# A change to a kernel

A Trainium2 kernel in Tile for eight cores. Each change is traced through the code before it is run; then its result is given, and at the end why.

## The inputs

From the reference program:

~~~python
D_MODEL = 2048
BATCH = 1
SEQ = 256
DEPTH = 1
CTX_LEN = 256
GRID_W = 64
Q_BLOCK = 128
ROPE_THETA = 10000.0
EPS = 1e-6
ADA_CHUNKS = 6
A_HEADS = 16
A_KV_HEADS = 4
A_HEAD_DIM = 128
B_HEADS = 8
B_HEAD_DIM = 64
B_V_DIM = 2 * B_HEAD_DIM
A_Q = A_HEADS * A_HEAD_DIM
A_KV = A_KV_HEADS * A_HEAD_DIM
B_QK = B_HEADS * 2 * B_HEAD_DIM
B_V = B_HEADS * B_V_DIM
KV_WIDTH = 2 * A_KV + B_QK + B_V
IN_WIDTH = KV_WIDTH + A_Q + B_QK + 2 * D_MODEL
D_FF = -(-8 * D_MODEL // (3 * 256)) * 256
kernel_name = "hybrid_gqa_diffattn_prefix_dit_block"
_drawn_inputs = setup_float32
def setup_float32(seed: int = 0) -> dict:
    key = jax.random.key(0)
    ks = jax.random.split(key, 24)
    f32 = jnp.float32
    L = DEPTH
    def w(k, shape, fan_in, s=1.0):
        return jax.random.normal(k, shape, f32) * (s * fan_in ** -0.5)
    def gain(k, shape):
        return 1.0 + 0.05 * jax.random.normal(k, shape, f32)
    return {
        'x': jax.random.normal(ks[0], (BATCH, SEQ, D_MODEL), f32),
        'c': jax.random.normal(ks[1], (BATCH, D_MODEL), f32),
        'ctx': jax.random.normal(ks[2], (BATCH, CTX_LEN, D_MODEL), f32),
        'c_ctx': jax.random.normal(ks[3], (D_MODEL,), f32),
        'w_ada': w(ks[4], (L, D_MODEL, ADA_CHUNKS * D_MODEL), D_MODEL, 0.5),
        'b_ada': 0.02 * jax.random.normal(ks[5], (L, ADA_CHUNKS * D_MODEL), f32),
        'norm1_g': gain(ks[6], (L, D_MODEL)),
        'w_in': w(ks[7], (L, D_MODEL, IN_WIDTH), D_MODEL),
        'q_norm_a': gain(ks[8], (L, A_HEAD_DIM)),
        'k_norm_a': gain(ks[9], (L, A_HEAD_DIM)),
        'q_norm_b': gain(ks[10], (L, B_HEAD_DIM)),
        'k_norm_b': gain(ks[11], (L, B_HEAD_DIM)),
        'lam_q1': 0.1 * jax.random.normal(ks[12], (L, B_HEAD_DIM), f32),
        'lam_k1': 0.1 * jax.random.normal(ks[13], (L, B_HEAD_DIM), f32),
        'lam_q2': 0.1 * jax.random.normal(ks[14], (L, B_HEAD_DIM), f32),
        'lam_k2': 0.1 * jax.random.normal(ks[15], (L, B_HEAD_DIM), f32),
        'subln_g': gain(ks[16], (L, B_V_DIM)),
        'w_br_a': w(ks[17], (L, A_Q, D_MODEL), A_Q),
        'w_br_b': w(ks[18], (L, B_V, D_MODEL), B_V),
        'w_out': w(ks[19], (L, D_MODEL, D_MODEL), D_MODEL),
        'norm2_g': gain(ks[20], (L, D_MODEL)),
        'w_ff_gate': w(ks[21], (L, D_MODEL, D_FF), D_MODEL),
        'w_ff_up': w(ks[22], (L, D_MODEL, D_FF), D_MODEL),
        'w_ff_down': w(ks[23], (L, D_FF, D_MODEL), D_FF),
    }
def setup_float32(seed=0):
    import zlib
    import numpy as np
    out = dict(_drawn_inputs(seed))
    spreads = {}
    factors = {'norm1_g': 8.0,
     'q_norm_a': 8.0,
     'k_norm_a': 8.0,
     'q_norm_b': 8.0,
     'k_norm_b': 8.0,
     'lam_q1': 8.0,
     'lam_k1': 4.166,
     'lam_q2': 64.0,
     'lam_k2': 8.0,
     'subln_g': 7.505,
     'norm2_g': 3.681}
    for name, (base, spread) in spreads.items():
        noise = np.random.default_rng([zlib.crc32(name.encode()), seed]).standard_normal(out[name].shape)
        drawn = base * np.exp(spread * noise) if base else spread * noise
        out[name] = __import__('jax').numpy.asarray(drawn.astype(out[name].dtype))
    for name, factor in factors.items():
        out[name] = (out[name] * factor).astype(out[name].dtype)
    return out
def setup_inputs():
    return {k: jnp.asarray(v).astype(jnp.bfloat16) for k, v in setup_float32(0).items()}
~~~

## The kernel

This version passes the check below. Parts that the changes do not touch are left out, as marked.

~~~python
import math
import numpy as np
import ml_dtypes
import concourse.bass as bass
from concourse.libnrt import PhysicalAddress, get_dma_mask_from_physical, logical_to_physical_core_id
from concourse import mybir
BF = mybir.dt.bfloat16
F32 = mybir.dt.float32
F16 = mybir.dt.float16
AF = mybir.ActivationFunctionType
ALU = mybir.AluOpType
AX = mybir.AxisListType
# ... lines 13 to 26 left out
def _rope_tables():
    def ang(hd):
        nf = hd // 4
        freqs = (10000.0 ** (-np.arange(nf, dtype=np.float32) / nf)).astype(np.float32)
        row = np.repeat(np.arange(4, dtype=np.float32), 64)
# ... lines 32 to 36 left out
def kernel(tc, ins, outs):
    nc = tc.nc
    V, A, P, T, S = nc.vector, nc.scalar, nc.gpsimd, nc.tensor, nc.sync
    SYNC = mybir.DependencyInfo(mybir.DependencyClass.Sync, mybir.DependencyReason.DATA)
    NOSYNC = mybir.DependencyInfo(mybir.DependencyClass.NoSync, mybir.DependencyReason.DATA)
    hist, limit, ordered = [], [LIMIT], []
    def wd(dst, src):
        d = S.dma_start(out=dst, in_=src)
        if len(hist) >= 8:
            tc.add_manual_dep(d.ins, hist[-limit[0]].ins.name, SYNC, reason="bound the loads in flight")
        if ordered:
            tc.add_manual_dep(d.ins, hist[-1].ins.name, NOSYNC, reason="the loads keep their order")
        hist.append(d)
# ... lines 50 to 52 left out
    own_d = nc.inline_tensor(np.repeat(np.eye(8, dtype=np.float32)[:, None, :], 128, axis=1), "own_const")
    rope_d = nc.inline_tensor(_rope_tables(), "rope_const")
    with tc.sbuf_pool(name="cst", bufs=1) as cst, \
# ... lines 56 to 73 left out
        bufA = cst.tile([128, 4144], BF, name="bufA")
# ... lines 75 to 79 left out
        cg = bufA[:, 0:4096].bitcast(F16).rearrange("p (r k n) -> p r k n", r=8, k=16)
        xg = bufB[:].rearrange("p j r n -> p (j r n)").bitcast(F16).rearrange("p (r k n) -> p r k n", r=8, k=16)
        kvg = bufB[:].rearrange("p j r n -> p (j r n)").bitcast(F16).rearrange("p (r n) -> p r n", r=8)
        with tc.collective(replica_groups=GROUPS, shared_outs=[g1[:], gg[:], bufA[:], bufB[:], bufO[:]], sems=16) as cc:
            sem = list(cc.sems)
            def send(dst, src, pat="R p f -> S p R f", form="repeat", s=None):
                s = sem.pop(0) if s is None else s
                inc = cc.remote_dma_broadcast_einops(dst, src, remote_sem=s, **{form: pat})
                return lambda **k: cc.wait_inc(s, inc, acquire=[dst], **k)
            def bcast(*a, block=False, **k):
                send(*a, **k)(block_collective=block)
# ... lines 91 to 124 left out
            pid = S.partition_id()
            S.dma_start(out=xc[:, 0, :], in_=ins["x"][0, bass.ds(pid * 32, 32), :].rearrange("n (q d) -> (n q) d", q=4))
            bav = ins["b_ada"][0].rearrange("(c r j q) -> c r j q", c=6, r=8, j=2)
            wada = ins["w_ada"][0].rearrange("(k p) c -> p k c", p=128)
# ... lines 129 to 134 left out
            for j in range(2):
                S.dma_start(out=sv[50 + 6 * j:56 + 6 * j, :], in_=bav[:, bass.ds(pid, 1), j, :].rearrange("c r q -> (c r) q"))
            S.dma_start(out=sv[48:50, :], in_=ins["norm2_g"][0].rearrange("(r j q) -> r j q", r=8, j=2)[bass.ds(pid, 1), :, :].rearrange("r j q -> (r j) q"))
            wa[1] = load_ada(1)
            m1_done = []
            def ada_mv(w, ch, out2):
                for j in range(2):
# ... lines 142 to 145 left out
                    m1_done.append(e_)
            win = ins["w_in"][0].rearrange("(k p) c -> p k c", p=128)
# ... lines 148 to 157 left out
            def load_wi(segs, dst, width, parts, kk):
                ds = []
                for k0, n in parts:
                    w = slot()[:, 0:n * width].rearrange("p (k c) -> p k c", k=n)
                    for a in range(0, n, kk):
                        m = min(kk, n - a)
                        for o, w_, base, kind in segs:
                            ds.append(wd(w[:, a:a + m, o:o + w_], win[:, k0 + a:k0 + a + m, bass.ds(coff(base, kind), w_)]))
                    for k in range(n):
                        dst[k0 + k] = w[:, k, :]
                return ds
            EN = mybir.EngineType
            with tc.manual_schedule(engines={EN.PE, EN.DVE, EN.Activation, EN.Pool, EN.SP}):
# ... lines 171 to 175 left out
                A.dma_start(out=sv[0:16, :], in_=ins["c"][0].rearrange("(k p) -> k p", p=128))
                A.dma_start(out=sv[16:32, :], in_=ins["c_ctx"][:].rearrange("(k p) -> k p", p=128))
                A.dma_start(out=ident[:], in_=ident_d[:])
                A.dma_start(out=xc[:, 1, :], in_=ins["ctx"][0].rearrange("n (q d) -> (n q) d", q=4))
                A.activation(th[:, 0:1], mhalf[:, 0:1], AF.Tanh)
                P.dma_start(out=grp[:], in_=grp_d[:])
                P.dma_start(out=sv[32:48, :], in_=ins["norm1_g"][0].rearrange("(k p) -> k p", p=128))
                for nm, o, w_ in (('q_norm_a', 0, 128), ('k_norm_a', 128, 128), ('q_norm_b', 256, 64), ('k_norm_b', 320, 64), ('subln_g', 768, 128), ('lam_q1', 512, 64), ('lam_k1', 576, 64)):
                    P.dma_start(out=gv[:, o:o + w_], in_=ins[nm][:, :])
# ... lines 185 to 204 left out
                for i in range(2):
# ... lines 206 to 209 left out
                    if i == 0:
                        s0 = sem.pop(0)
                        inc0 = cc.remote_dma_broadcast_einops(xg.rearrange("p r k n -> p r (k n)"), xst[:, 0, :, :].rearrange("p k n -> p (k n)"),
                                                              remote_sem=s0, repeat="R p f -> S p R f")
                        for nm, o, w_ in (('lam_q2', 640, 64), ('lam_k2', 704, 64), ('k_norm_b', 384, 64)):
                            P.dma_start(out=gv[:, o:o + w_], in_=ins[nm][:, :])
# ... lines 216 to 220 left out
                inc0 += cc.remote_dma_broadcast_einops(g1[:].rearrange("p r a b c -> p r (a b c)"), m1[:].rearrange("p a b c -> p (a b c)"),
                                                       remote_sem=s0, repeat="R p f -> S p R f")
# ... lines 223 to 230 left out
                for d in dA[:4]:
                    tc.add_manual_dep(d.ins, m1_done[-1].ins.name, SYNC, reason="the first exchanges go ahead of the loads")
                cc.wait_inc(s0, inc0, acquire=[g1[:], bufB[:]])
# ... lines 234 to 248 left out
                tc.add_manual_dep(cc.last_trigger.ins, dA[2].ins.name, SYNC, reason="the first loads go ahead of the exchange of ctx")
                for d in mods:
                    tc.add_manual_dep(cc.last_trigger.ins, d.ins.name, SYNC, reason="the buffer of x is free when ctx has come")
# ... lines 252 to 257 left out
            S.dma_start(out=own[:], in_=own_d[:].rearrange("a p r -> p a r")[:, bass.ds(pid, 1), :].rearrange("p a r -> p (a r)"))
            wd(xo[:], ins["x"][0].rearrange("(t p) c -> p t c", p=128)[:, :, bass.ds(pid * 256, 256)])
# ... lines 260 to 264 left out
            wba = wload(ins["w_br_a"], 16, 4)
            wbb = wload(ins["w_br_b"], 8, 4)
# ... lines 267 to 270 left out
            ordered.append(1)
            wot = wload(ins["w_out"], 16, 2)
# ... lines 273 to 290 left out
                    mid()
                P.tensor_tensor(out=rr[:, 0:n], in0=ms[:, 0:n], in1=mhalf[:, 0:n], op=ALU.pow)
                return rr
            ad = cst.tile([128, 4, 2, 2], F32, name="ad")
            gm = cst.tile([128, 2], F32, name="gm")
            A2 = cst.tile([128, 2], F32, name="A2")
            xso0 = cst.tile([128, 256], BF, name="xso0")
            xso1 = cst.tile([128, 262], BF, name="xso1")
            xso = [xso0[:].rearrange("p (j c) -> p j c", j=2), xso1[:, 0:258].rearrange("p (j c) -> p j c", j=2)]
            xoT = cst.tile([128, 2, 256], BF, name="xoT")
            pB, pCB, mas = [], [], []
            bA = bufA[:, 0:4096].rearrange("p (t r h n) -> p t r h n", t=2, r=8, h=2)
            def steps():
                for l_ in (pB, pCB):
                    for _ in range(2):
                        l_.append(bankp("pb"))
                for k in range(16):
                    for rt in range(2):
                        T.matmul(pB[rt][:, 0:384], hT[:, k, 128 * rt:128 * rt + 128], wB[k][:, 0:384], start=(k == 0), stop=(k == 15))
                        yield 0.197
                for c in range(2):
                    for k in range(16):
                        for rt in range(2):
                            T.matmul(pCB[c][:, 128 * rt:128 * rt + 128], hcT[:, k, 128 * rt:128 * rt + 128], wB[k][:, 128 * c:128 * c + 128],
                                     start=(k == 0 and rt == 0), stop=(k == 15 and rt == 1))
                            yield 0.066
                for t in range(2):
                    for ab in range(2):
                        pg = bank("pg")
                        for j in range(2):
                            for k in range(16):
                                T.matmul(pg[:, 128 * j:128 * j + 128], wgt[ab][:, k, 128 * j:128 * j + 128], hT[:, k, 128 * t:128 * t + 128], start=(k == 0), stop=(k == 15))
                                if (j, k) != (1, 15):
                                    yield 0.066
                        A.activation(tg[:, ab, :, 128 * t:128 * t + 128], pg[:, 0:256].rearrange("p (j n) -> p j n", j=2), AF.Tanh, scale=0.5)
                        yield 0.066
                    yield from amerge(t)
            def amerge(t):
                pba = bank("pba")
                for j in range(2):
                    for r in range(8):
                        for hd in range(2):
                            T.matmul(pba[:, 128 * j:128 * j + 128], wba[:, 2 * r + hd, 128 * j:128 * j + 128], bA[:, t, r, hd, :],
                                     start=(r == 0 and hd == 0), stop=(r == 7 and hd == 1))
                            if (j, r, hd) != (1, 7, 1):
                                yield 0.066
                ma = f_tile(256, "ma")
                V.scalar_tensor_tensor(out=ma.rearrange("p (j n) -> p j n", j=2), in0=tg[:, 0, :, 128 * t:128 * t + 128], scalar=1.0,
                                       in1=pba[:, 0:256].rearrange("p (j n) -> p j n", j=2), op0=ALU.add, op1=ALU.mult)
                mas.append(ma)
                yield 0.066
            def x_cols():
                pxo = bankb("pxo")
                for j in range(2):
                    for t in range(2):
                        T.transpose(pxo[:, 256 * j + 128 * t:256 * j + 128 * t + 128], xo[:, t, 128 * j:128 * j + 128], ident[:])
                A.copy(xoT[:].rearrange("p a b -> p (a b)"), pxo[:, 0:512])
            onesh = cst.tile([128, 1], F16, name="onesh")
            scf = cst.tile([128, 16], F32, name="scf")
            gfin = gq[:].bitcast(F16).rearrange("p (a n) -> p a n", a=3)
            gfin4 = scr[:].rearrange("p t n -> p (t n)")[:, 0:384].bitcast(F16).rearrange("p (a n) -> p a n", a=3)
            def mv_acc(w, ks, acc, gfin=gfin, end=16):
                vks, pks = [k for k in range(end) if k % 3 != 1], range(1, end, 3)
                for k in ks:
                    if k % 3 == 1:
                        gt = acc[1] if k == 1 else sq2[:, k // 3 % 2, :]
                        A.activation(gt, w[:, k, :], AF.Copy, scale=scf[:, k:k + 1])
                        if k > 1:
                            P.tensor_tensor(out=gfin[:, 1, :] if k == pks[-1] else acc[1], in0=acc[1], in1=gt, op=ALU.add)
                        continue
                    a = 2 * ((k - (k + 1) // 3) % 2)
                    if k in (0, 2):
                        V.tensor_scalar(out=acc[a], in0=w[:, k, :], scalar1=scf[:, k:k + 1], scalar2=None, op0=ALU.mult)
                    else:
                        V.scalar_tensor_tensor(out=gfin[:, a, :] if k in vks[-2:] else acc[a], in0=w[:, k, :], scalar=scf[:, k:k + 1], in1=acc[a], op0=ALU.mult, op1=ALU.add)
            def mv_sum(gfin=gfin, w=None, ks=()):
                pm = bank("pm")
                for j in range(2):
                    for k in ks:
                        T.matmul(pm[:, j:j + 1], w[:, k, 128 * j:128 * j + 128], sc[:, k, 0:1], start=(k == ks[0]), stop=False)
# ... lines 371 to 376 stand in the diff
                        T.matmul(pm[:, 2 * j:2 * j + 2], wa[ch][:, k, 128 * j:128 * j + 128], sc[:, k, :], start=(k == 0 and j == 0), stop=(k == 15 and j == 1))
                if half == 0:
# ... lines 379 to 385 stand in the diff
                c_ = next(G, 9.0)
                done[0] += 1
                return c_
            def fill(us):
                while us > 0:
                    us -= step()
            def fill_to(n):
                while done[0] < n and step() < 9:
                    pass
            class Attn:
                def __init__(self, insts, vidx, bf, bb):
                    self.bf, self.bb = bf, bb
                    self.insts, self.vidx = insts, vidx
                    self.ps, self.nb, self.pr, self.sm, self.rc, self.st = [], [], [], [], {}, {}
                    self.pt, self.po = {}, {}
                def score(self):
                    for qt, inst in self.insts:
                        ps = self.bf("sc")
                        T.matmul(ps[:], qT[:, inst, 128 * qt:128 * qt + 128], kT[:, inst // 2, :], start=True, stop=True)
                        self.ps.append(ps)
                def soft(self, i):
                    nm = tmp.tile([128, 1], F32, tag="nm", bufs=8, name="nm")
                    V.tensor_reduce(out=nm[:], in_=self.ps[i][:], axis=AX.X, op=ALU.max, negate=True)
                    pr = tmp.tile([128, 512], BF, tag="pr", bufs=4, name="pr")
                    sm = tmp.tile([128, 1], F32, tag="sm", bufs=8, name="sm")
                    A.activation(pr[:], self.ps[i][:], AF.Exp, bias=nm[:], accum_out=sm[:])
                    self.pr.append(pr)
                    self.sm.append(sm)
                def recip(self, i):
                    rc = tmp.tile([128, 1], F32, tag="rc", bufs=8, name="rc")
                    V.reciprocal(rc[:], self.sm[i][:])
                    self.rc[i] = rc
                def trans(self, i):
                    self.pt[i] = self.bb("pT")
                    for m in range(4):
                        T.transpose(self.pt[i][:, m * 128:m * 128 + 128], self.pr[i][:, 128 * m:128 * m + 128], ident[:])
                def copy(self, i, eng):
                    st = tmp.tile([128, 512], BF, tag="st", bufs=4, name="st")
                    (V.tensor_copy if eng is V else A.copy)(st[:], self.pt[i][:, 0:512])
                    self.st[i] = st
                def out(self, i):
                    self.po[i] = self.bf("po")
                    for m in range(4):
                        T.matmul(self.po[i][:, 0:128], self.st[i][:, m * 128:m * 128 + 128], vv[:, m, self.vidx, :], start=(m == 0), stop=(m == 3))
            with tc.manual_schedule(engines={EN.PE, EN.DVE, EN.Activation, EN.Pool}):
                pA = [bank("pa") for _ in range(2)]
                pCA = [bank("pca") for _ in range(2)]
                def proj_A(k0, lat):
                    h_, pb, c0 = (hT, pA, 0) if lat else (hcT, pCA, 256)
                    for k in range(k0, k0 + 4):
                        for rt in range(2):
                            T.matmul(pb[rt][:, 0:384 - c0], h_[:, k, 128 * rt:128 * rt + 128], wA[k][:, c0:384], start=(k == 0), stop=(k == 15))
                proj_A(0, 1)
                pgv = [bankp("pgv") for _ in range(2)]
                T.matmul(pgv[0][:, 0:384], onesb[:], gv[:, 0:384], start=True, stop=True)
                T.matmul(pgv[1][:, 0:384], onesb[:], gv[:, 512:896], start=True, stop=True)
                for o, w_, s_ in ((0, 128, 128 ** -0.5), (128, 128, 1.0), (256, 64, 64 ** -0.5), (320, 64, 1.0)):
                    V.tensor_scalar(out=gq[:, o:o + w_], in0=pgv[0][:, o:o + w_], scalar1=s_, scalar2=None, op0=ALU.mult)
                A.activation(sg[:], pgv[1][:, 256:384], AF.Copy, scale=0.8)
                T.matmul(pgv[1][:, 384:385], gv[:, 128:256], onesb[:, 0:1], start=True, stop=True)
                T.matmul(pgv[1][:, 385:386], gv[:, 320:448], onesb[:, 0:1], start=True, stop=True)
                TB = cst.tile([128, 2, 2, 2, 64], F32, name="TB")
                wait_c()
                modulate(hcT, cg, 1)
                def tables(tb, half, base, segs, rts=(0, 1)):
                    for rt in rts:
                        cosv, sinv = rope[:, rt, base:base + half], rope[:, rt, base + half:base + 2 * half]
                        for i, o in segs:
                            g_ = gq[:, o:o + 2 * half]
                            V.tensor_tensor(out=tb[:, rt, 0, i, :].rearrange("p (h d) -> p h d", h=2), in0=cosv.unsqueeze(1).to_broadcast([128, 2, half]),
                                            in1=g_.rearrange("p (h d) -> p h d", h=2), op=ALU.mult)
                            V.scalar_tensor_tensor(out=tb[:, rt, 1, i, 0:half], in0=sinv, scalar=-1.0, in1=g_[:, half:2 * half], op0=ALU.mult, op1=ALU.mult)
                            V.tensor_tensor(out=tb[:, rt, 1, i, half:2 * half], in0=sinv, in1=g_[:, 0:half], op=ALU.mult)
                tables(TA, 64, 0, ((0, 0), (1, 128)))
                P.memset(onesh[:], 1.0)
                P.tensor_copy(scf[:], sc[:, :, 0])
                for rt in range(2):
                    cosv, sinv, nsin = rope[:, rt, 128:160], rope[:, rt, 160:192], rope[:, rt, 192:224]
                    for i, o in ((0, 320), (1, 256)):
                        g_ = gq[:, o:o + 64]
# ... lines 466 to 483 left out
                for k0, lat in ((0, 0), (4, 0), (8, 1), (8, 0), (12, 1), (12, 0)):
                    proj_A(k0, lat)
                s_kv = sem.pop(0)
                told = cc.remote_sem_update_broadcast(s_kv, release=[bufA[:, 0:4096]]).ins.remote_sem_inc()
# ... lines 488 to 493 left out
                for arm in tc.SwitchCoreId([EN.Pool], n=128):
                    for lg in (arm.logical ^ 1, arm.logical):
                        to = PhysicalAddress.from_phys(logical_to_physical_core_id(lg, arm.node_id_4, trn_type="TRN2"))
                        mask = get_dma_mask_from_physical(arm.pa.phys, to.phys)
                        cc.remote_dma(kvg[:, arm.logical % 2, :], kvf, remote_sem=s_kv, pid=to.pnc, routing_id=to.rid, dma_engine_mask=mask)
                wait_kv = lambda: cc.wait_inc(s_kv, told + 2 * bin(mask).count("1"), acquire=[kvg[:, 0:2, :]])
# ... lines 500 to 558 left out
                sA, incA = sem.pop(0), []
                def heads(qt, f, mid=None):
                    poa = bankb("poa")
                    oas = []
                    for hd in range(2):
# ... lines 564 to 568 left out
                        oas.append(oa)
# ... lines 570 to 575 left out
                    incA.append(cc.remote_dma_broadcast_einops(bufA[:, 2048 * qt:2048 * qt + 2048].rearrange("p (r b) -> p r b", r=8), oT[:, qt, :],
                                                               remote_sem=sA, repeat="R p f -> S p R f"))
# ... lines 578 to 584 left out
                def squares_B():
                    for rt in range(2):
                        x4.append(pB[rt][:, 0:384].rearrange("p (u s d) -> p u s d", u=3, s=2)[:, 0:3:2, :, :])
# ... lines 588 to 595 left out
                def rows_B(rt):
# ... lines 597 to 603 left out
                    xks.append((t1, t2))
# ... lines 605 to 668 left out
                cc.wait_inc(sA, sum(incA), acquire=[bufA[:, 0:4096]], block_collective=False)
# ... lines 670 to 687 left out
                sB, incB = sem.pop(0), []
# ... lines 689 to 704 left out
                def send_B(g, o1, ro, f):
# ... lines 706 to 711 left out
                    for d in held if g else ():
                        tc.add_manual_dep(d.ins, c_.ins.name, SYNC, reason="the exchange of the heads goes ahead of the loads")
                    incB.append(cc.remote_dma_broadcast_einops(bufO[:, :, 128 * g:128 * g + 128], oT[:, 2, 128 * g:128 * g + 128], remote_sem=sB, repeat="R p f -> S p R f"))
# ... lines 715 to 736 left out
                B.recip(3)
                d0 = diff_r(*d0)
                fill(0.85)
                B.out(2)
                B.out(3)
                d1 = diff_r(*diff(1))
                send_B(0, *d0, 1.5)
                send_B(1, *d1, 0.9)
                cc.wait_inc(sB, sum(incB), acquire=[bufO[:]], block_collective=False)
                TAf = TA[:].rearrange("p a b c d -> p (a b c d)")
                acc2 = [TAf[:, 256 * a:256 * a + 256] for a in range(3)]
                acc4 = [ksq[:, 0:256], ksq[:, 256:512], TAf[:, 768:1024]]
                mv_acc(wa[2], range(11), acc2)
                fill_to(192)
                mv_acc(wa[2], range(11, 16), acc2)
                fill(2.9)
                mg = cst.tile([128, 2, 2, 128], BF, name="mg")
                xn_ = cst.tile([128, 2, 2, 128], BF, name="xnew")
                bB = bufB[:].rearrange("p t r (j n) -> p t r j n", j=2)
                bx = [bufA[:, 0:2048].rearrange("p (r j c) -> p r j c", r=8, j=2), bufA[:, 2048:4144].rearrange("p (r c) -> p r c", r=8)[:, :, 0:258].rearrange("p r (j c) -> p r j c", j=2)]
                sent4 = []
                def merge(t):
                    pbb = [bankp("pbb")] * 2 if t == 0 else [bankp("pbb") for _ in range(2)]
                    mb = f_tile(256, "mb")
                    s_, inc = sem.pop(0), 0
                    for j in range(2):
                        for r in range(8):
                            T.matmul(pbb[j][:, 128 * j:128 * j + 128], wbb[:, r, 128 * j:128 * j + 128], bufO[:, r, 128 * t:128 * t + 128], start=(r == 0), stop=(r == 7))
                        if t == 0 and j == 0:
                            continue
                        js = slice(j if t else 0, j + 1)
                        ns = slice(128 * js.start, 128 * js.stop)
                        V.scalar_tensor_tensor(out=mb[:, ns].rearrange("p (j n) -> p j n", n=128), in0=tg[:, 1, js, 128 * t:128 * t + 128], scalar=1.0,
                                               in1=pbb[j][:, ns].rearrange("p (j n) -> p j n", n=128), op0=ALU.add, op1=ALU.mult)
                        sent4.append(V.tensor_tensor(out=mg[:, t, js, :].rearrange("p j n -> p (j n)"), in0=mas[t][:, ns], in1=mb[:, ns], op=ALU.add))
                        inc += cc.remote_dma_broadcast_einops(bufB[:, t, :, ns], mg[:, t, js, :].rearrange("p j n -> p (j n)"), remote_sem=s_, repeat="R p f -> S p R f")
                    cc.wait_inc(s_, inc, acquire=[bufB[:, t, :, :]], block_collective=False)
                sent5, sqs = [], []
                xA = sq2[:].rearrange("p a n -> p (a n)")[:, 0:256].rearrange("p (j n) -> p j n", j=2)
                def out_proj(t):
                    pw = [bankp("pw") for _ in range(2)]
                    xs = xso[t]
                    if t == 0:
                        s_, inc = sem.pop(0), 0
                        for j in range(2):
                            A.activation(xA[:, j, :], xoT[:, j, 0:128], AF.Copy, scale=A2[:, j:j + 1])
                    def resid(j):
                        V.scalar_tensor_tensor(out=xn_[:, t, j, :], in0=pw[j][:, 0:128], scalar=gm[:, j:j + 1], in1=xoT[:, j, 128 * t:128 * t + 128],
                                               op0=ALU.mult, op1=ALU.add)
                    for j in range(2):
                        for jj in range(2):
                            for r in range(8):
                                T.matmul(pw[j][:, 0:128], wot[:, 2 * r + jj, 128 * j:128 * j + 128], bB[:, t, r, jj, :],
                                         start=(jj == 0 and r == 0), stop=(jj == 1 and r == 7))
                        if t == 0:
                            sent5.append(V.scalar_tensor_tensor(out=xs[:, j, 0:128], in0=pw[j][:, 0:128], scalar=gA[:, j:j + 1], in1=xA[:, j, :], op0=ALU.mult, op1=ALU.add))
                            inc += cc.remote_dma_broadcast_einops(bx[0][:, :, j, :], xs[:, j, 0:128], remote_sem=s_, repeat="R p f -> S p R f")
                        else:
                            resid(j)
                            (A.activation(xs[:, j, 0:128], xn_[:, t, j, :], AF.Copy, scale=A2[:, j:j + 1]) if j == 0 else
                             V.tensor_scalar(out=xs[:, j, 0:128], in0=xn_[:, t, j, :], scalar1=A2[:, j:j + 1], scalar2=None, op0=ALU.mult))
                    if t == 0:
                        cc.wait_inc(s_, inc, acquire=[bx[0]], block_collective=False)
                        for j in range(2):
                            resid(j)
                    sqs.append(A.activation(sqb[:, :, 128 * t:128 * t + 128], xn_[:, t, :, :], AF.Square, scale=2048 ** -0.5))
                merge(0)
                mv_acc(wa[4], range(11), acc4, gfin4, 11)
                fill_to(10000)
                merge(1)
                pm = mv_sum()
                V.tensor_tensor(out=ad[:, 0, :, 0], in0=pm[:, 0:2], in1=svT[:, 52:59:6], op=ALU.add)
                V.tensor_scalar(out=gm[:], in0=ad[:, 0, :, 0], scalar1=0.5, scalar2=None, op0=ALU.mult)
                pm = mv_sum(gfin4, wa[4], range(11, 16))
                V.tensor_tensor(out=ad[:, 2, :, 0], in0=pm[:, 0:2], in1=svT[:, 54:61:6], op=ALU.add)
                V.scalar_tensor_tensor(out=A2[:], in0=ad[:, 2, :, 0], scalar=1.0, in1=svT[:, 48:50], op0=ALU.add, op1=ALU.mult)
                gA = cst.tile([128, 2], F32, name="gA")
                V.tensor_tensor(out=gA[:], in0=gm[:], in1=A2[:], op=ALU.mult)
                out_proj(0)
                pm3 = bank("pm")
# ... lines 817 to 822 stand in the diff
            rB = cst.tile([128, 256], F32, name="rB")
            rBc = []
            e5 = bufA[:, 2048:4144].rearrange("p (r c) -> p r c", r=8)
            def row_sums():
                pss = bank("pss")
                for t in range(2):
# ... lines 829 to 835 stand in the diff
                rs2 = cst.tile([128, 2], F32, name="rs2")
                P.tensor_tensor(out=rs2[:], in0=ss2[:], in1=mhalf[:, 0:2], op=ALU.pow)
                return rs2
            def make_rB(rs2):
                prs = bank("prs")
                for t in range(2):
                    V.tensor_scalar(out=drs[:, 0, t, :], in0=ident[:], scalar1=rs2[:, t:t + 1], scalar2=None, op0=ALU.mult)
                    V.scalar_tensor_tensor(out=drs[:, 1, t, :], in0=ident[:], scalar=rs2[:, t:t + 1], in1=drs[:, 0, t, :], op0=ALU.mult, op1=ALU.subtract)
                for i in range(2):
                    T.matmul(prs[:, 0:256], onesk[:], drs[:, i, :, :].rearrange("p t n -> p (t n)"), start=(i == 0), stop=(i == 1))
                rBc.append(V.tensor_copy(rB[:], prs[:, 0:256]))
            fg = ins["w_ff_gate"][0].rearrange("(k p) c -> p k c", p=128)
            fu = ins["w_ff_up"][0].rearrange("(k p) c -> p k c", p=128)
            wg = {}
            lasts = []
            def load_ff(c0, nc_, per):
                for k0 in range(0, 16, per):
                    n = min(per, 16 - k0)
                    w = slot()[:, 0:2 * nc_ * n].rearrange("p (k g c) -> p k g c", k=n, g=2)
                    for k in range(n):
                        wg[c0, k0 + k] = w[:, k, :, :]
                    if c0:
                        lasts.append((k0, n, w))
                    for a, m in ((0, 4), (4, 2), (6, 2)) if c0 == 0 and k0 else [(a, 2) for a in range(0, n, 2)]:
                        for gu, f_ in enumerate((fg, fu)):
                            yield wd(w[:, a:a + m, gu, :], f_[:, k0 + a:k0 + a + m, c0:c0 + nc_])
            lds = []
            for d in load_ff(0, 256, 8):
                lds.append(d)
                if len(lds) == 8:
                    limit[0] += 2
            limit[0] = LIMIT + 1
            c1 = load_ff(256, 448, 4)
            for d in lds[4:]:
                tc.add_manual_dep(d.ins, sent4[2].ins.name, SYNC, reason="the exchange of the merged rows goes ahead of the loads")
            lds = lds[6:]
# ... lines 872 to 879 stand in the diff
            def ff_w(f, gu, k):
                if f == 5:
                    return wl[:, k, :, :].rearrange("p a b -> p (a b)")
                return wg[0, k][:, gu, 128 * f:128 * f + 128] if f < 2 else wg[256, k][:, gu, 128 * f - 256:128 * f - 128]
            V.memset(act[64:128, 5, :], 0.0)
            def ff_one(pb, f, gu, t, k, start, stop):
# ... lines 886 to 892 stand in the diff
                                ff_one(pg[f][gu], f, gu, 0, k, k == 0, False)
                    if (0, k0) in hooks:
# ... lines 895 to 908 stand in the diff
            def ff_mid():
                pg = {f: [bank("pgu") for _ in range(2)] for f in (2, 3)}
                cut = 12
                for k in range(cut):
                    for f in pg:
                        for gu, pb in enumerate(pg[f]):
                            for t in range(2):
                                ff_one(pb, f, gu, t, k, k == 0 and t == 0, False)
                pg4.extend(bankp("pgu") for _ in range(2))
                for gu, pb in enumerate(pg4):
                    for k in range(4):
                        for t in range(2):
                            ff_one(pb, 4, gu, t, k, k == 0 and t == 0, False)
                for f in pg:
                    for gu, pb in enumerate(pg[f]):
                        for k in range(cut, 16):
                            for t in range(2):
                                ff_one(pb, f, gu, t, k, False, k == 15 and t == 1)
                return pg
            def ff_last(f):
                pg = {f: pg4 if f < 5 else [bankp("pgu")]}
                k0 = 4 if f < 5 else 0
                for gu, pb in enumerate(pg[f]):
                    for t in range(2):
                        for k in range(k0, 16):
                            ff_one(pb, f, gu, t, k, k == 0 and t == 0, k == 15 and t == 1)
                return pg
            def ff_ev(pg):
                for f, pb in pg.items():
                    n = 128 if f < 5 else 64
                    pgt = pb[0][0:n]
                    pup = pb[1] if f < 5 else pb[0][64:128]
                    rb = rB[:] if f < 5 else rB[64:128]
                    bs = tmp.tile([128, 2], F32, tag="bs", bufs=4, name="bs")
                    V.tensor_copy(bs[0:n, 0:1], pgt[:, 256:257])
                    bg, bu = bs[0:n, 0:1], bs[0:n, 1:2]
                    ta = f_tile(256, "ta")
                    tu = f_tile(256, "tu")
                    V.tensor_tensor(out=ta[0:n], in0=pgt[:, 0:256], in1=rB[0:n], op=ALU.mult)
                    V.tensor_copy(bs[0:n, 1:2], pup[:, 256:257])
                    V.tensor_tensor(out=tu[0:n], in0=pup[:, 0:256], in1=rb, op=ALU.mult)
                    sl = f_tile(256, "sl")
                    A.activation(sl[0:n], ta[0:n], AF.Silu, bias=bg)
                    ev = V.scalar_tensor_tensor(out=act[0:n, f, :], in0=tu[0:n], scalar=bu, in1=sl[0:n], op0=ALU.add, op1=ALU.mult)
                    evs.append(ev)
            evs = []
            rs2 = []
            accs = [tgb[:, 256 * a:256 * a + 256] for a in range(3)]
            def own_rows(t):
                for r in range(8):
                    c_ = A.activation(xm[:, t, r, :, :], xn_[:, t, :, :], AF.Copy, scale=own[:, r:r + 1])
                    tc.add_manual_dep(c_.ins, sqs[1].ins.name, NOSYNC, reason="the exchange of the rows goes ahead of the copies")
            def gate_mv():
                pm = mv_sum(w=wa[5], ks=range(12, 16))
                gl = cst.tile([128, 2], F32, name="gl")
                V.tensor_tensor(out=gl[:], in0=pm[:, 0:2], in1=svT[:, 55:62:6], op=ALU.add)
                bcast(gg[:], gl[:])
            with tc.manual_schedule(engines={EN.PE, EN.DVE, EN.Activation, EN.Pool}):
                xm = slot()[:, 0:4096].rearrange("p (t r j n) -> p t r j n", t=2, r=8, j=2)
                own_rows(0)
                own_rows(1)
                pg = ff_first({(0, 0): lambda: (rs2.append(row_sums()), rest_c1()), (1, 1, 0): lambda: make_rB(rs2[0])})
                wa[5] = load_ada(5)
                ff_ev(pg)
                pg = ff_mid()
                for i, (k0, n, w) in enumerate(lasts):
                    (V.tensor_copy if i % 2 else A.copy)(wl[:, k0:k0 + n, :, :], w[:, :, :, 384:448])
                mv_acc(wa[5], range(6), accs, end=12)
                ff_ev(pg)
                mv_acc(wa[5], range(6, 12), accs, end=12)
                pg = ff_last(4)
                ff_ev(pg)
                pg = ff_last(5)
                gate_mv()
                ff_ev(pg)
            wdn = [slot()[:, 0:4096].rearrange("p (k c) -> p k c", k=2) for _ in range(3)]
            P.memset(wdn[2][64:128, 1, :], 0.0)
            for h in range(2):
                cs_ = slice(1024 * h, 1024 * h + 1024)
                for k in range(6):
                    w = wdn[k // 2][:, k % 2, cs_]
                    n = min(128, 704 - 128 * k)
                    wd(w[0:n], ins["w_ff_down"][0, 128 * k:128 * k + n, cs_])
            pT = hbuf[:, 4096:8192].rearrange("p (t h s n) -> p t h s n", t=2, h=2, s=8)
            bi = bufB[:].rearrange("p t r n -> p (t r n)").rearrange("p (t h r n) -> p t h r n", t=2, h=2, r=8)
            bo = bufA[:, 0:4096].rearrange("p (t h r n) -> p t h r n", t=2, h=2, r=8)
# ... lines 995 to 997 left out
            def down(t, h, groups, hooks={}):
# ... lines 999 to 1005 left out
                if t == 0:
                    for i in range(2):
                        pds.append((bank if i % 2 else bankp)("pd"))
# ... lines 1009 to 1022 left out
            def scatter(t, hs):
                s_, inc = sem.pop(0), 0
                for h in hs:
                    inc += cc.remote_dma_broadcast_einops(bi[:, t, h, :, :], pT[:, t, h, :, :], remote_sem=s_, rearrange="R p S f -> S p R f")
                return lambda: cc.wait_inc(s_, inc, acquire=[bi[:, t, h, :, :] for h in hs], block_collective=False)
            fins = []
            def gather(t, hs, wait):
                wait()
                s_, inc = sem.pop(0), 0
                for h in hs:
# ... lines 1033 to 1035 left out
                    fins.append((V.tensor_copy if t and h else A.copy)(fin[:, t, h, :], pf[:, 0:128]))
                    inc += cc.remote_dma_broadcast_einops(bo[:, t, h, :, :], fin[:, t, h, :], remote_sem=s_, repeat="R p f -> S p R f")
                cc.wait_inc(s_, inc, acquire=[bo[:, t, h, :, :] for h in hs], block_collective=False)
# ... lines 1039 to 1048 left out
            def store(t, c0, c1, after=None):
                d = S.dma_start(out=outs[0][0, 128 * t:128 * t + 128, c0:c1], in_=bo[:, t, :, :, :].rearrange("p h r n -> p (h r n)")[:, c0:c1])
                if after is not None:
                    tc.add_manual_dep(d.ins, after.ins.name, SYNC, reason="the exchange of the sums goes ahead of the store")
# ... lines 1053 to 1056 left out
~~~

## The check

Each version is built for the chip and then run in the instruction-level simulator with its race detector on. The run must end, and the outputs must be finite and agree with the reference within bounds. A version can fail by a data race, a semaphore race, a deadlock, NaN or inf, wrong values, a read of memory that it has not written, or a refusal by the build. The simulator fills memory that was never written with NaN and refuses most reads of bytes that still belong to an earlier tile. Tile gives a tile its slot at its first write; tiles of one tag take their slots in the order in which the code first writes them, while other ready work may be reordered; a deadlock over slots is found when the kernel is built. The race detector takes semaphore waits and drains, with what follows from them, as order. Queue order serves between TensorE's matmuls and transposes, except in the row-tile case below; on another engine it does not order a compute instruction's write after an earlier compute instruction's read, whatever the distance. It also counts as data races, when nothing orders them, two engines on one PSUM bank and 32-partition quadrant, reads included; two matmuls from different row tiles of one tiling mode into one bank and quadrant; and two Pool instructions in which different Q7 cores both read or both write the same 16 partitions, the cores being counted from each operand's start partition. A wait on an engine's compute instruction covers its earlier compute instructions. Most reads of SBUF or PSUM bytes last written under another tensor's name are refused, padding included.

## Change 1, to the kernel above

~~~diff
--- before.py
+++ after.py
@@ -371,6 +371,7 @@
                     for a in range(3):
                         T.matmul(pm[:, j:j + 1], gfin[:, a, 128 * j:128 * j + 128], onesh[:], start=(a == 0 and not ks), stop=(a == 2))
                 return pm
+            shift, s5 = [], []
             def matvec(ch, pm, half):
                 for j in range(2):
                     for k in range(8 * half, 8 * half + 8):
@@ -379,7 +380,7 @@
                     return
                 V.tensor_tensor(out=ad[:, ch - 2, :, :], in0=pm[:, 0:4].rearrange("p (j c) -> p j c", j=2),
                                 in1=svT[:, 50 + ch:57 + ch:6].unsqueeze(2).to_broadcast([128, 2, 2]), op=ALU.add)
-                V.tensor_copy(xso[1][:, :, 128], ad[:, 1, :, 0])
+                shift.append(V.tensor_copy(xso[1][:, :, 128], ad[:, 1, :, 0]))
             G = steps()
             done = [0]
             def step():
@@ -817,6 +818,8 @@
                 matvec(3, pm3, 0)
                 out_proj(1)
                 matvec(3, pm3, 1)
+                s5.append(sem.pop(0))
+                s5.append(cc.remote_dma_broadcast_einops(bufA[:, 2048:4144].rearrange("p (r c) -> p r c", r=8)[:, :, 0:258], xso1[:, 0:258], remote_sem=s5[0], repeat="R p f -> S p R f"))
             onesk = cst.tile([128, 128], BF, name="onesk")
             P.memset(onesk[:], 1.0)
             drs = cst.tile([128, 2, 2, 128], BF, name="drs")
@@ -829,7 +832,8 @@
                     for j in range(2):
                         T.matmul(pss[:, t:t + 1], sqb[:, j, 128 * t:128 * t + 128], onec[:], start=(j == 0), stop=(j == 1))
                 sqs.append(V.tensor_copy(xso1[:, 258:262].bitcast(F32), pss[:, 0:2]))
-                bcast(bufA[:, 2048:4144].bitcast(F32).rearrange("p (r c) -> p r c", r=8), xso1[:].bitcast(F32))
+                inc = cc.remote_dma_broadcast_einops(e5[:, :, 258:262], xso1[:, 258:262], remote_sem=s5[0], repeat="R p f -> S p R f")
+                cc.wait_inc(s5[0], s5[1] + inc, acquire=[bufA[:, 2048:4144]], block_collective=False)
                 ss2 = cst.tile([128, 2], F32, name="ss2")
                 V.reduce_sum(ss2[:], e5[:, :, 258:262].bitcast(F32).rearrange("p r t -> p t r"), axis=AX.X)
                 V.tensor_scalar(out=ss2[:], in0=ss2[:], scalar1=EPS, scalar2=None, op0=ALU.add)
@@ -872,8 +876,8 @@
             for d in lds:
                 tc.add_manual_dep(d.ins, sent5[1].ins.name, SYNC, reason="the exchange of the rows goes ahead of the loads")
             def rest_c1():
-                for d in lds[-2:]:
-                    tc.add_manual_dep(d.ins, sqs[2].ins.name, SYNC, reason="the exchange of the rows goes ahead of the loads")
+                for d in lds[-4:]:
+                    tc.add_manual_dep(d.ins, shift[0].ins.name, SYNC, reason="the exchange of the rows goes ahead of the loads")
                 for i, d in enumerate(c1):
                     if i < 5:
                         tc.add_manual_dep(d.ins, sqs[2].ins.name, SYNC, reason="the exchange of the rows goes ahead of the loads")
@@ -886,7 +890,7 @@
                 T.matmul(pb[:, 128 * t:256 + t - 128 * (1 - t)], ff_w(f, gu, k), bx[t][:, k // 2, k % 2, :], start=start, stop=stop)
             def ff_first(hooks):
                 pg = {f: [bankp("pgu") for _ in range(2)] for f in (0, 1)}
-                for k0, n in ((0, 3), (3, 1), (4, 4), (8, 4), (12, 2)):
+                for k0, n in ((0, 3), (3, 1), (4, 4), (8, 4)):
                     for gu in range(2):
                         for f in pg:
                             for k in range(k0, k0 + n):
@@ -895,14 +899,14 @@
                         hooks[0, k0]()
                 for f in pg:
                     for gu, pb in enumerate(pg[f]):
-                        for k in range(14):
+                        for k in range(12):
                             ff_one(pb, f, gu, 1, k, False, False)
                         if (1, f, gu) in hooks:
                             hooks[1, f, gu]()
                 for f in pg:
                     for gu, pb in enumerate(pg[f]):
                         for t in range(2):
-                            for k in range(14, 16):
+                            for k in range(12, 16):
                                 ff_one(pb, f, gu, t, k, False, k == 15 and t == 1)
                 return pg
             pg4 = []
~~~

### Trace

1. Hunks in order.
 - Hunk 1: new lists `shift, s5`.
 - Hunk 2: `matvec` records its copy into `xso[1][:, :, 128]` in `shift`.
 - Hunk 3: after `matvec(3, pm3, 1)`, a semaphore is popped into `s5[0]`, and `xso1[:, 0:258]` is broadcast into columns 0:258 of each 262-wide row of `bufA[:, 2048:4144]`. The increment goes into `s5[1]`.
 - Hunk 4: `row_sums` drops its whole-row `bcast` (131 F32). It sends only columns 258:262 on the same semaphore, then waits for the sum.
 - Hunk 5: `rest_c1` gates `lds[-4:]` on `shift[0]`, where it gated `lds[-2:]` on `sqs[2]`.
 - Hunks 6 and 7: `ff_first` cuts at k = 12 instead of 14.
 No tile, tag or PSUM bank is added.

2. Names and shapes. `shift, s5` stand at the level of `def matvec`, before any printed call. The printed `matvec` calls are with channel 3 and `pm3`; half 0 returns early, so half 1 appends once and `shift[0]` is that copy. `s5[0]` is a semaphore and `s5[1]` an increment. `row_sums` is called later from `ff_first`, so both exist. `e5` is defined after hunk 3, which is why hunk 3 writes the rearrange out in full. 4144 − 2048 = 2096 = 8 · 262, so the view is [128, 8, 262], and its slices are [128, 8, 258] and [128, 8, 4]. The sources are [128, 258] and [128, 4]. The pattern "R p f -> S p R f" gives p, R, f with f equal to the source width both times. A strided destination is the form already used for `bx[0][:, :, j, :]`, and an 8-byte row per partition is what `bcast(gg[:], gl[:])` sends (two F32).

3. Does the first send carry finished data? `xso[1]` is `xso1[:, 0:258]` viewed as j = 2, c = 129. Columns 0..127 and 129..256 come from `out_proj(1)` (`A.activation(xs[:, j, 0:128], ...` for j = 0 and `V.tensor_scalar` for j = 1). Columns 128 and 257 come from `V.tensor_copy(xso[1][:, :, 128], ad[:, 1, :, 0])`. All 258 are written under the name `xso1`, in program order before the send, and Tile supplies the semaphores for these read-after-write dependencies. No unwritten column leaves the core.

4. Does a later write hit bytes the first send is still reading? The next write to the tile is `V.tensor_copy(xso1[:, 258:262].bitcast(F32), pss[:, 0:2])`, at bytes 516..523. The send reads bytes 0..515. They are disjoint; 516 is a multiple of 4, so the F32 operand is aligned. The second send reads 516..523 after that copy.

5. Semaphore count. Formerly `row_sums` popped one semaphore through `send`; now hunk 3 pops one and `row_sums` none, so the total is unchanged. No other pop stands between `out_proj(1)` and `row_sums`. Every core posts both sends onto `s5[0]`, and there is a single wait, `s5[1] + inc`, the total of both from all senders. Can other increments satisfy it early? Nothing else is sent on that semaphore, and a partial mix of firsts and seconds stays below the total. `merge(1)` adds two sends on `s_` and waits once in the same way. The wait acquires `bufA[:, 2048:4144]`, which is the union of both destinations.

6. The serious question: the first send now leaves earlier. Can it land on a peer still reading the old contents of `bufA[:, 2048:4096]`? Those bytes are `bA` for t = 1, read by `amerge(1)` on TensorE. Following the chain on the peer: `amerge(1)` is drained by `fill_to(10000)`; its matmuls end in `pba`, and V writes `ma`. `merge(1)` computes `mg[:, 1, js, :]` from `mas[1]` and sends both j parts. So a peer's `merge(1)` sends come after its reads of `bA`.
 On the sender: `cc.wait_inc(s_, inc, acquire=[bufB[:, t, :, :]]...)` for t = 1 needs both parts from all cores, and `out_proj(1)` multiplies `bB[:, t, r, jj, :]` for r = 0..7 into `pw`. From `pw` come `xn_` and `xs`, which the send reads. So the send follows every peer's last read of that half. The order holds by data and semaphores alone; the later departure that was removed was not what made it safe. Columns 4096:4144 have no reader before this in the printed lines.

7. Who reads the landing area before the wait? `bx[1]` is read by `ff_one` with t = 1, and `e5` by `V.reduce_sum`. In `ff_first`, the first group k = 0..2 uses t = 0, that is `bx[0]`, in `bufA[:, 0:2048]`. Hook (0, 0) then runs `row_sums` with the wait; t = 1 products come only from the second loop on. `reduce_sum` follows the wait too. Both read under the name `bufA`, which the acquire covers.

8. Two sends write neighbouring bytes of one row: 516 and then 8. The Trainium skill's DMA page says transfers below 512 B are read-modify-write on the engine, as a bandwidth remark, and its warning about lost writes concerns accesses to the same bytes. These two name disjoint bytes, so no byte has two writers.

9. Loads. `load_ff(0, 256, 8)` gives 8 loads for k0 = 0 (four pairs) and 6 for k0 = 8 (a = 0 with m = 4, a = 4, a = 6), in total 14. `lds[6:]` leaves 8, and `lds[-4:]` are gate and up for k = 12, 13 and for k = 14, 15. Could waiting on `shift[0]` make a cycle? `shift[0]` needs `matvec(3, pm3, 1)` on TensorE, ahead of everything in `ff_first`. It depends on `wa[3]` and `out_proj`'s place in the queues, none of which needs k ≥ 12 of the gate weights. The load of `wa[3]` is in left-out lines. For the last two loads the new gate is earlier than the old one, `sqs[2]`, since V runs the shift copy before the `pss` copy. For k = 12, 13 it is an extra gate, but on an instruction that precedes their first use. `c1` still waits on `sqs[2]`, after which loads in kept order follow. No cycle appears.

10. `ff_first` coverage. First loop, t = 0: 0..2, 3, 4..7, 8..11, with `start` at k = 0. Second loop, t = 1: k = 0..11, start False. Third: t = 0 then t = 1, k = 12..15, `stop` at k = 15, t = 1. Each k occurs once per t. Output columns are 0:128 for t = 0 and 128:257 for t = 1. The single `start` clears the bank's written-bits, so the t = 1 first product overwrites, and the groups use disjoint columns. Each bank's `start` at k = 0, t = 0 precedes its t = 1 work. Hooks (0, 0) and (1, 1, 0) both still exist as keys, so `make_rB` runs before `ff_ev`.

11. Pool neighbours. The first send sits after the `out_proj(0)` sends and before `P.memset(onesk[:], 1.0)`. It waits for `xso1` from ACT and V, neither of which waits for a later Pool instruction: `A2`, `gm` and `pm3` are V and TensorE work. `P.tensor_tensor(out=rs2[:]...` follows the wait for the rows through `ss2`. The queue has no loop.

12. Weighing. No fault follows from the printed lines. The riskiest new access is the early remote write into `bufA[:, 2048:4144]` on peers. It is closed by the t = 1 `cc.wait_inc(s_, inc, acquire=[bufB[:, t, :, :]]...)` in `merge`, since the sums received there are made after each peer's `amerge(1)` reads. Forecast: the version should pass.

Verdict before the run: it passes the check (chance of passing: 88 in 100).

### Result

The version produced NaN or inf.

~~~text
concourse.bass_interp.WorkerFailure: Worker process crashed during simulation: 8 (exit code 1)
Worker 8 raised bass_rust.NonfiniteError: xso1_397 has 1 nan elements, 0.1953125%
~~~

## Trying a fix

The message gives 1 nan element in `xso1`, 0.1953125%, which is 1 of 512. That is 128 partitions by 4 BF elements, the source `xso1[:, 258:262]` of the new send in `row_sums`; the first send reads 128 × 258 elements. `V.tensor_copy(xso1[:, 258:262].bitcast(F32), pss[:, 0:2])` stores two F32 sums there. Read as BF, each sum splits into two halves, and the low half is bare mantissa bits, which can spell a BF NaN although the sum is finite. The former `bcast` read the row as F32; the change's `inc = ...` line dropped that view. The repair has to send these bytes as F32, at source and destination. The first send carries real BF values and may stay. `gl` and `gg` are sent in the dtype they hold.

~~~diff
--- before.py
+++ after.py
@@ -833,5 +833,5 @@
                         T.matmul(pss[:, t:t + 1], sqb[:, j, 128 * t:128 * t + 128], onec[:], start=(j == 0), stop=(j == 1))
                 sqs.append(V.tensor_copy(xso1[:, 258:262].bitcast(F32), pss[:, 0:2]))
-                inc = cc.remote_dma_broadcast_einops(e5[:, :, 258:262], xso1[:, 258:262], remote_sem=s5[0], repeat="R p f -> S p R f")
+                inc = cc.remote_dma_broadcast_einops(e5[:, :, 258:262].bitcast(F32), xso1[:, 258:262].bitcast(F32), remote_sem=s5[0], repeat="R p f -> S p R f")
                 cc.wait_inc(s5[0], s5[1] + inc, acquire=[bufA[:, 2048:4144]], block_collective=False)
                 ss2 = cst.tile([128, 2], F32, name="ss2")
~~~

The send then reads 256 finite F32 sums, and `V.reduce_sum` already reads the same F32 view of `e5`, so no BF read of these bytes is left in the printed lines. The bytes, the semaphore and the announced count stay. The view is [128, 8, 2] against [128, 2], which fits the pattern. The risk is a second fault that the NaN hid: the earlier remote write into `bufA`, or the new gates on `lds[-4:]`. Steps 6 and 9 hold, so passing is likely. Chance of passing: 88 in 100.

The patched version passed the check.

The run confirms that viewing the second send as F32 ends the NaN report and that the check finds no second fault behind it; the patched version was not run on a chip. The patch only quiets the check: the same eight bytes per partition travel on the same semaphore, and nothing is given up. "`gl` and `gg` are sent in the dtype they hold" partly guesses, since `gg`'s declaration is left out. No printed line shows another place to mend.

## Why change 1 failed

The check also judges an operand during the run, in the dtype of the view that reads it, and not by the dtype in which its bytes were stored. Before the change, `xso1[:].bitcast(F32)` in the replaced `bcast` kept the sums whole.

On a chip only the checker objects: both sides of the failing send are BF16, so nothing is cast, and the Trainium skill's DMA page describes the default operation as a memcpy. Not run there.

The trace in hindsight. Step 4 stopped short. It says, truly, "516 is a multiple of 4, so the F32 operand is aligned. The second send reads 516..523 after that copy." It checked bytes and order, and took it for granted that the dtype of the view did not matter. Step 2 came nearer: it counted widths and cited `bcast(gg[:], gl[:])` as "two F32", without noting that there the source `gl` is an F32 tile while both views of the new send are BF16.

The reader showed it as well as the writer: `e5[:, :, 258:262].bitcast(F32)` takes the landed bytes as F32. Step 7 named that `V.reduce_sum` as a reader of `e5` and again looked only at order and name.

The counts in steps 5, 9 and 10 stand. Step 12 named the early remote write as the riskiest access; its closure holds, and the patched version passes with that write in place. The risk lay in the second send. Its sentence "No fault follows from the printed lines" is false, and the forecast built on it failed: the dtypes of the writer, the send and the reader were all printed.

To carry over. When a change splits a transfer of a tile that holds mixed dtypes, check that no F32 value is read through a BF16 view. The wider view is harmless here: two finite BF16 values read as one F32 take the sign and exponent of the upper one and stay finite, which is why the former `bcast` could read the whole row as F32. F32 bytes sent as bf16 can read as NaN to a finite check even though the copied bytes are right.
